# A change to a kernel

A Trainium2 kernel in Tile for eight cores. Each change is traced through the code before it is run; then its result is given, and at the end why.

## The inputs

From the reference program:

~~~python
D_MODEL = 1024
BATCH = 1
SEQ = 512
DEPTH = 2
N_BRANCH = 4
HEAD_DIM = 64
BRANCH_WIDTH = D_MODEL // N_BRANCH
N_HEADS = BRANCH_WIDTH // HEAD_DIM
NORM_EPS = 1e-6
RW_DECAY_LORA = 64
RW_AAA_LORA = 64
RW_GATE_LORA = 128
RW_DECAY_SCALE = 0.606531
RW_LN_EPS = 64e-5
SB_BLOCK = 128
RET_CHUNK = 128
RET_GN_EPS = 1e-5
ROPE_BASE = 10000.0
CONV_WIDTH = 31
CONV_LN_EPS = 1e-5
D_FF = 2816
N_EXPERTS = 8
TOP_K = 2
D_FF_EXPERT = 1408
MOE_BLOCK = 256
RW_IN = 3 * BRANCH_WIDTH + RW_DECAY_LORA + RW_AAA_LORA + RW_GATE_LORA
SB_IN = 3 * BRANCH_WIDTH
RET_IN = 4 * BRANCH_WIDTH
CONV_IN = 2 * BRANCH_WIDTH
N_IN = RW_IN + SB_IN + RET_IN + CONV_IN
MIX_SPLITS = [RW_IN, RW_IN + SB_IN, RW_IN + SB_IN + RET_IN]
RW_SPLITS = [BRANCH_WIDTH, 2 * BRANCH_WIDTH, 3 * BRANCH_WIDTH,
             3 * BRANCH_WIDTH + RW_DECAY_LORA, 3 * BRANCH_WIDTH + RW_DECAY_LORA + RW_AAA_LORA]
kernel_name = "hybrid_rwkv7_stickbreak_retnet_conformer_moe"
~~~

The reference program's inputs, by name, type and shape, before any split over the cores:

~~~text
x: bfloat16 [1, 512, 1024]
norm_mix: bfloat16 [2, 1024]
w_in: bfloat16 [2, 1024, 3328]
rw_mu: bfloat16 [2, 1024]
rw_w0: bfloat16 [2, 256]
rw_w2: bfloat16 [2, 64, 256]
rw_a0: bfloat16 [2, 256]
rw_a2: bfloat16 [2, 64, 256]
rw_g2: bfloat16 [2, 128, 256]
rw_k_k: bfloat16 [2, 256]
rw_k_a: bfloat16 [2, 256]
rw_r_k: bfloat16 [2, 4, 64]
rw_ln_w: bfloat16 [2, 256]
rw_ln_b: bfloat16 [2, 256]
sb_q_norm: bfloat16 [2, 64]
sb_k_norm: bfloat16 [2, 64]
ret_gn: bfloat16 [2, 256]
conv_dw: bfloat16 [2, 31, 256]
conv_b: bfloat16 [2, 256]
conv_ln_w: bfloat16 [2, 256]
conv_ln_b: bfloat16 [2, 256]
w_gate: bfloat16 [2, 4, 1024, 1024]
w_branch: bfloat16 [2, 4, 256, 1024]
w_out: bfloat16 [2, 1024, 1024]
norm_ffn: bfloat16 [2, 1024]
ffn_w1: bfloat16 [1, 1024, 2816]
ffn_w3: bfloat16 [1, 1024, 2816]
ffn_w2: bfloat16 [1, 2816, 1024]
router: bfloat16 [1, 1024, 8]
moe_w1: bfloat16 [1, 8, 1024, 1408]
moe_w3: bfloat16 [1, 8, 1024, 1408]
moe_w2: bfloat16 [1, 8, 1408, 1024]
~~~

## The kernel

This version passes the check below. Parts that the changes do not touch are left out, as marked.

~~~python
import numpy as np
import ml_dtypes
from concourse import mybir
import concourse.bass as bass
BF = mybir.dt.bfloat16
F32 = mybir.dt.float32
AF = mybir.ActivationFunctionType
OP = mybir.AluOpType
ALL = ("core_a", "core_b", "hbm")
GROUPS = [list(range(8))]
S = 512
D = 1024
def input_shard_spec():
    return {
        "w_gate": (None, None, None, ALL),
        "w_branch": (None, None, None, ALL),
        "w_out": (None, None, ALL),
        "ffn_w1": (None, None, ALL),
        "ffn_w3": (None, None, ALL),
        "ffn_w2": (None, ALL, None),
        "moe_w1": (None, ALL, None, None),
        "moe_w3": (None, ALL, None, None),
        "moe_w2": (None, ALL, None, None),
    }
def _consts():
# ... lines 26 to 33 left out
    def bd(n):
        return ((s // n) == (t // n)).astype(np.float32)
# ... lines 36 to 39 left out
    c["dup2"] = np.tile(np.eye(64), (2, 2)).astype(bf)
    c["id4"] = np.tile(np.eye(128), (1, 2)).astype(bf)
# ... lines 42 to 47 left out
    rot = np.concatenate([cs, cs, -sn, sn], 0).astype(np.float32)
# ... lines 49 to 80 left out
    c["iota"] = np.tile(np.arange(192, dtype=np.float32), (128, 1)).astype(bf)
    return c
def kernel(tc, ins, outs):
    nc = tc.nc
    V, A, G, T = nc.vector, nc.scalar, nc.gpsimd, nc.tensor
# ... lines 86 to 94 left out
    with tc.sbuf_pool(name="cst", bufs=1) as CP, tc.sbuf_pool(name="wt", bufs=1) as WP, \
# ... lines 96 to 99 left out
        def ps(shape=(128, 512), dt=F32, tag="po"):
            return (PR if tag == "pr" else PS).tile(list(shape), dt, name="bank_" + tag, tag=tag)
        def pr(shape=(128, 512), dt=F32):
            return ps(shape, dt, "pr")
        gate_to = [None]
        def wload(out, in_):
            d = nc.sync.dma_start(out=out, in_=in_)
            if gate_to[0]:
                tc.add_manual_dep(d.ins, gate_to[0], mybir.DependencyInfo(mybir.DependencyClass.Sync, mybir.DependencyReason.DATA),
                                  reason="after the exchange")
        def load(pool, name, shape, dt, src, tag=None):
            t_ = pool.tile(list(shape), dt, name=name, tag=tag or name, bufs=2 if tag == "wi" else 1)
            wload(t_[:], src)
            return t_
        def cload(name, dt, per_core=False):
            src = cd[name]
            shp = list(src.shape)
            if per_core:
                a = src[bass.ds(pid, 1)]
                return load(CP, "c_" + name, shp[1:], dt, a.rearrange("o p f -> (o p) f"))
            return load(CP, "c_" + name, shp, dt, src[:])
        xt = P.tile([128, 4, D], BF, name="xt", tag="big0")
# ... lines 122 to 124 left out
        identb = cload("ident", BF)
        pcol = {}
        nmb = CP.tile([128, 8], BF, name="nmb")
        nc.sync.dma_start(out=nmb[:], in_=ins["norm_mix"][0].rearrange("(j p) -> p j", p=128))
        for nm in ("norm_mix", "norm_ffn"):
            pcol[nm] = CP.tile([128, 2, 8], F32, name="pf_" + nm)
        V.tensor_copy(pcol["norm_mix"][:, 0], nmb[:])
        onesf = CP.tile([128, 1], F32, name="onesf")
        V.memset(onesf[:], 1.0)
        nhalf = CP.tile([128, 8], F32, name="nhalf")
        V.memset(nhalf[:], -0.5)
        onesb = CP.tile([128, 128], BF, name="onesb")
        V.memset(onesb[:], 1.0)
        w_in = ins["w_in"]
        COLS = [(0, 0, 64), (64, 256, 64), (128, 512, 64), (192, 1280, 64), (576, 2048, 64), (704, 1792, 64),
                (832, 1024, 64), (896, 2560, 64), (960, 1536, 64), (1024, 2304, 64)]
        def load_win_a(l):
            src = w_in[l].rearrange("(j p) c -> p j c", p=128)
            wi = WP.tile([128, 8, 1152], BF, name="wi", tag="wi", bufs=2)
            for dst, so, n in COLS[:2]:
                nc.sync.dma_start(out=wi[:, :, dst:dst + n], in_=src[:, :, bass.ds(h64 + so, n)])
            nc.sync.dma_start(out=wi[:, :, 256:512], in_=src[:, :, 768:1024])
            for dst, so, n in COLS[2:3]:
                nc.sync.dma_start(out=wi[:, :, dst:dst + n], in_=src[:, :, bass.ds(h64 + so, n)])
            return wi
        def load_win_b(l, wi, copy):
            src = w_in[l].rearrange("(j p) c -> p j c", p=128)
            for k, so in ((0, 2816), (1, 3072)):
                nc.sync.dma_start(out=wi[:, :, 1088 + 32 * k:1120 + 32 * k], in_=src[:, :, bass.ds(pid * 32 + so, 32)])
            for dst, so, n in COLS[3:]:
                nc.sync.dma_start(out=wi[:, :, dst:dst + n], in_=src[:, :, bass.ds(h64 + so, n)])
            wc = WP.tile([128, 8, 2, 4, 32], BF, name="wc")
            for s in range(4):
                copy(wc[:, :, :, s, :], wi[:, :, 1088:1152].rearrange("p j (k c) -> p j k c", k=2))
            for base in (576, 704):
                copy(wi[:, :, base + 64:base + 96], wi[:, :, base + 32:base + 64])
                copy(wi[:, :, base + 96:base + 128], wi[:, :, base:base + 32])
            return wc
        def load_merge(l):
            wg = WP.tile([128, 4, 8, 128], BF, name="wg")
            for i in range(4):
                wload(wg[:, i], ins["w_gate"][l, i].rearrange("(j p) c -> p j c", p=128))
            wb = WP.tile([128, 4, 4, 128], BF, name="wb")
            for i, base in ((0, 0), (1, 64), (2, 0), (3, 64)):
                wload(wb[base:base + 64, i], ins["w_branch"][l, i].rearrange("(h p) c -> p h c", p=64))
            wo = WP.tile([128, 8, 128], BF, name="wo")
            wload(wo[:], ins["w_out"][l].rearrange("(j p) c -> p j c", p=128))
            return wg, wb, wo
        def col(name, src, n, dyn=None, dup=False):
            f_ = CP.tile([128, 2], F32, name="pf_" + name)
            a = (src if dyn is None else src[:, bass.ds(dyn, n)]).rearrange("l c -> c l")
            for o in (0, 64)[:1 + dup]:
                nc.gpsimd.dma_start(out=f_[o:o + n, :], in_=a)
            pcol[name] = f_
        def mu_half(dst, off, n, dyn=True):
            mu = ins["rw_mu"]
            src = mu[:, bass.ds(h64g + off, n)] if dyn else mu[:, off:off + n]
            nc.gpsimd.dma_start(out=dst, in_=src.rearrange("l c -> c l"))
        def taps(l):
            for s in range(4):
                st = (30 - s) % 4
                n = 8 if s < 3 else 7
                src = ins["conv_dw"][l][st:31:4, bass.ds(pidg * 32, 32)]
                nc.gpsimd.dma_start(out=pcol["dw"][32 * s:32 * s + 32, l, 8 - n:8], in_=src.rearrange("m c -> c m"))
        def full(nm, l):
            nc.gpsimd.dma_start(out=pcol[nm][:, l], in_=ins[nm][l].rearrange("(j p) -> p j", p=128))
        def load_params_a():
            muf = CP.tile([128, 4, 2], F32, name="muf")
            omu = CP.tile([128, 4, 2], F32, name="omu")
            V.memset(muf[:], 0.0)
            pcol["mu"], pcol["omu"] = muf, omu
            mu_half(muf[0:64, 0, :], 0, 64)
            mu_half(muf[64:128, 0, :], 256, 64)
# ... lines 198 to 202 left out
            for nm in ("rw_w0", "rw_a0"):
                V.tensor_scalar(pcol[nm][0:64], pcol[nm][0:64], 0.5, None, op0=OP.mult)
            ka = CP.tile([64, 2], F32, name="omka")
            V.tensor_scalar(ka[:], pcol["rw_k_a"][0:64], -0.5, 1.0, op0=OP.mult, op1=OP.add)
            V.tensor_scalar(pcol["rw_k_a"][0:64], pcol["rw_k_a"][0:64], 0.5, None, op0=OP.mult)
            pcol["omka"] = ka
        def load_params_b():
            muf, omu = pcol["mu"], pcol["omu"]
            mu_half(muf[0:64, 1, :], 512, 64)
            mu_half(muf[:, 3, :], 896, 128, False)
            for q in (1, 3):
                V.tensor_scalar(omu[:, q], muf[:, q], -1.0, 1.0, op0=OP.mult, op1=OP.add)
            dwf = CP.tile([128, 2, 8], F32, name="dwf")
            V.memset(dwf[:], 0.0)
            pcol["dw"] = dwf
            taps(0)
        def load_params_c():
            col("conv_b", ins["conv_b"], 32, dyn=pidg * 32)
            col("sb_q_norm", ins["sb_q_norm"], 64)
            col("sb_k_norm", ins["sb_k_norm"], 64)
            col("rw_r_k", ins["rw_r_k"].rearrange("l h c -> l (h c)"), 64, dyn=h64g)
            for nm in ("rw_ln_w", "rw_ln_b", "ret_gn"):
                col(nm, ins[nm], 64, dyn=h64g)
            for nm in ("conv_ln_w", "conv_ln_b"):
                f_ = CP.tile([64, 2, 4], F32, name="pf_" + nm)
                for l in range(2):
                    nc.gpsimd.dma_start(out=f_[:, l], in_=ins[nm][l].rearrange("(j p) -> p j", p=64))
                pcol[nm] = f_
        def load_params_d():
            for nm in ("conv_ln_w", "conv_ln_b"):
                G.tensor_scalar(pcol[nm][:], pcol[nm][:], 0.5, None, op0=OP.mult)
        def load_params_e():
            full("norm_ffn", 0)
            full("norm_mix", 1)
            full("norm_ffn", 1)
            taps(1)
        def load_lora(l):
            w2 = WP.tile([128, 64], BF, name="rw2")
            a2 = WP.tile([128, 64], BF, name="ra2")
            g2 = WP.tile([128, 64], BF, name="rg2")
            wload(w2[0:64], ins["rw_w2"][l][:, bass.ds(h64, 64)])
            wload(a2[0:64], ins["rw_a2"][l][:, bass.ds(h64, 64)])
            wload(g2[:], ins["rw_g2"][l][:, bass.ds(h64, 64)])
            return w2, a2, g2
        def allgather(dst, src):
            with tc.collective(replica_groups=GROUPS, shared_outs=[dst[:]], sems=1) as cc:
                (rv,) = cc.sems
                inc = cc.remote_dma_broadcast_einops(dst[:], src[:], remote_sem=rv, repeat="R p f -> S p R f")
                cc.wait_inc(rv, inc, acquire=[dst[:]])
                return cc.triggers[-1].ins
        def alltoall(dst, src):
            with tc.collective(replica_groups=GROUPS, shared_outs=[dst[:]], sems=1) as cc:
                (rv,) = cc.sems
                inc = cc.remote_dma_broadcast_einops(dst[:], src[:], remote_sem=rv, rearrange="R p S f -> S p R f")
                cc.wait_inc(rv, inc, acquire=[dst[:]])
        pows = {}
        def rsqrt_cols(pool, src, n, nm):
            r = pool.tile([128, n], F32, name=nm)
            hi = pool.tile([128, n], BF, name=nm + "h")
            lo = pool.tile([128, n], BF, name=nm + "l")
            pows[nm] = G.tensor_tensor(r[:], src, nhalf[:, 0:n], op=OP.pow).ins
            V.tensor_copy(hi[:], r[:])
            V.tensor_tensor(lo[:], r[:], hi[:], op=OP.subtract)
            return hi, lo
        def bcast(out, parts, i0, n, m):
            for i in range(n):
                for k, r in enumerate(parts):
                    T.matmul(out[:, 128 * i:128 * i + 128], lhsT=r[:, i0 + i:i0 + i + 1].to_broadcast([128, m]), rhs=identb[:],
                             start=(k == 0), stop=(k == len(parts) - 1))
        RB = {"rf": 10, "sf": 4, "b1": 6, "rb": 12}
        def ring(tag, name, shape, dt=F32):
            return (R if tag[0] == "r" else F).tile(list(shape), dt, name=name, tag=tag, bufs=RB[tag])
        def t256(name, dt=F32, p=64, n=256):
            return ring("rf" if dt == F32 else "rb", name, [p, n], dt)
        xown = P.tile([128, S], F32, name="xown")
        hTp = P.tile([128, 8, S + 2], BF, name="hTp")
        V.memset(hTp[:, :, 0:2], 0.0)
        hT = hTp[:, :, 2:S + 2]
        zero1 = CP.tile([128, 1], F32, name="zero1")
        V.memset(zero1[:], 0.0)
        def first_norm():
            ss = P.tile([128, 4], F32, name="ss0")
            rs = P.tile([128, 4], F32, name="rs0")
            junk = P.tile([128, D], BF, name="junk", tag="big1")
            junk2 = P.tile([128, D], BF, name="junk2", tag="hid")
# ... lines 288 to 294 left out
            dg = F.tile([128, 4, 128], BF, name="dg0", tag="b1", bufs=RB["b1"])
            for b in range(4):
                V.tensor_scalar(dg[:, b], identb[:], rs[:, b:b + 1], None, op0=OP.mult)
            for j in range(8):
                p_ = pr() if j % 2 else ps()
                for b in range(4):
                    T.matmul(p_[:, 128 * b:128 * b + 128], lhsT=xt[:, b, 128 * j:128 * j + 128], rhs=dg[:, b], start=True, stop=True)
                if j % 2:
                    A.activation(hT[:, j], p_[:], AF.Copy, scale=pcol["norm_mix"][:, 0, j:j + 1])
                else:
                    V.tensor_scalar(hT[:, j], p_[:], pcol["norm_mix"][:, 0, j:j + 1], None, op0=OP.mult)
            p_ = ps((128, 512), BF)
            xo = P.tile([128, 4, 128], BF, name="xo", tag="send")
            V.tensor_copy(xo[:], xt[:, :, bass.ds(pidv * 128, 128)])
            for b in range(4):
                T.transpose(p_[:, 128 * b:128 * b + 128], xo[:, b], identb[:])
            V.tensor_copy(xown[:], p_[:])
            return pw.ins
        def row_rs(xg, nm):
            ss = P.tile([128, 4], F32, name=nm + "s")
            V.reduce_sum(ss[:], xg[:, :, S:S + 8].rearrange("p r (k b) -> p b r k", k=2), axis=mybir.AxisListType.XY)
            V.tensor_scalar(ss[:], ss[:], 1.0 / D, 1e-6, op0=OP.mult, op1=OP.add)
            rs = P.tile([128, 4], F32, name=nm)
            G.tensor_tensor(rs[:], ss[:], nhalf[:, 0:4], op=OP.pow)
            return rs
        def norm_from(xg, gain):
            rs = row_rs(xg, "nrs")
            rsb = P.tile([128, 4], BF, name="nrsb")
            V.tensor_copy(rsb[:], rs[:])
            xs = P.tile([128, 8, S], BF, name="xg2", tag="big2")
# ... lines 325 to 327 left out
            bcast(pb, (rsb,), 0, 4, 128)
            rr = ring("b1", "rr", [128, S], BF)
            A.activation(rr[:], pb[:], AF.Copy)
            for j in range(8):
                last = V.tensor_tensor(hT[:, j], xs[:, j], rr[:], op=OP.mult)
            return last
        def layer(l):
# ... lines 335 to 339 left out
            send = P.tile([128, S], BF, name="send", tag="send")
            mix = P.tile([128, 5632], BF, name="mix", tag="hid")
            def groupnorm(src, eps, nm, pool, yn, bank):
                st = pool.tile([128, 2, 6], F32, name=nm + "st")
                mv = pool.tile([128, 2, 2], F32, name=nm + "mv")
                rs = pool.tile([128, 2], F32, name=nm + "rs")
                for c in range(2):
                    V.bn_stats(st[:, c], src[:, c])
                for c in range(2):
                    V.bn_aggr(mv[:, c], st[:, c])
                V.tensor_scalar(rs[:], mv[:, :, 1], eps, None, op0=OP.add)
                pows[nm] = G.tensor_tensor(rs[:], rs[:], nhalf[:, 0:2], op=OP.pow).ins
                for c in range(2):
                    V.tensor_scalar(yn[:, c], src[:, c], mv[:, c, 0:1], rs[:, c:c + 1], op0=OP.subtract, op1=OP.mult)
                pT = bank((128, 256), BF)
                for c in range(2):
                    T.transpose(pT[0:64, 128 * c:128 * c + 128], yn[:, c], identb[:])
                return pT
            def projh(c0, m=128):
                p_ = pr()
                for j in range(8):
                    T.matmul(p_[0:m, 0:258], lhsT=wi[:, j, c0:c0 + m], rhs=hTp[:, j, bass.ds(o256, 258)], start=(j == 0), stop=(j == 7))
                return p_
            def proj(c0, m=128):
                p_ = ps()
                for j in range(8):
                    T.matmul(p_[0:m], lhsT=wi[:, j, c0:c0 + m], rhs=hT[:, j], start=(j == 0), stop=(j == 7))
                return p_
            def projq(c0):
                p_ = ps()
                for j in range(8):
                    T.matmul(p_[:, 0:256].rearrange("p (k i) -> p k i", k=4), lhsT=wi[:, j, c0:c0 + 128],
                             rhs=hT[:, j].rearrange("p (k i) -> p k i", k=4)[:, :, bass.ds(o64, 64)], start=(j == 0), stop=(j == 7))
                return p_
            def shifted(p_, n, idx, o):
                e = t256("sh", p=128)
                A.activation(e[0:n], p_[0:n, 2:258], AF.Copy, scale=pcol["omu"][0:n, idx, l:l + 1])
                V.scalar_tensor_tensor(o[0:n], p_[0:n, 1:257], pcol["mu"][0:n, idx, l:l + 1], e[0:n], op0=OP.mult, op1=OP.add)
                return o
            sbx = P.tile([128, 2048], F32, name="sbx", tag="big0")
            mtx = P.tile([128, 4096], BF, name="mtx", tag="big2")
            qs = sbx[0:64, 0:256]
            ks = sbx[0:64, 256:768]
            qn_ = sbx[0:64, 1540:1668].bitcast(BF)
            kn_ = sbx[0:64, 1668:1924].bitcast(BF)
            rk = shifted(projh(0), 128, 0, t256("rk", p=128))
# ... lines 386 to 388 left out
            kk0 = t256("kk0")
            V.tensor_scalar(kk0[:], k_, pcol["rw_k_k"][64:128, l:l + 1], None, op0=OP.mult)
            ksq0 = t256("ksq0")
            A.activation(ksq0[:], k_, AF.Square, scale=pcol["rw_k_k"][64:128, l:l + 1])
            tw = t256("tw", BF)
            A.activation(tw[0:64], wa[0:64], AF.Tanh)
            tw2 = t256("tw2", BF)
            V.tensor_copy(tw2[:], wa[64:128])
# ... lines 397 to 400 left out
            ss1 = R.tile([128, 2], F32, name="ss1")
            V.tensor_scalar(ss1[:], pn1[:, 0:2], 1e-24, None, op0=OP.max)
            vv = shifted(pvv, 64, 1, R.tile([64, 256], BF, name="vv"))
            vb = vv[:]
            gg = shifted(pgg, 128, 3, t256("gg", p=128))
            tg = R.tile([128, 256], BF, name="tg")
            A.activation(tg[:], gg[:], AF.Tanh, scale=0.5)
            rkk1 = rsqrt_cols(R, ss1[:], 2, "rs1")
            pz = pr()
            T.matmul(pz[0:64, 0:256], lhsT=w2t[0:64], rhs=tw[0:64], start=True, stop=True)
            mpz = T.matmul(pz[0:64, 256:512], lhsT=a2t[0:64], rhs=tw2[:], start=True, stop=True)
            lw = t256("lw")
            A.activation(lw[:], pz[0:64, 0:256], AF.Tanh, scale=0.5, bias=pc("rw_w0"))
            ta = t256("ta")
            A.activation(ta[:], pz[0:64, 256:512], AF.Tanh, scale=0.5, bias=pc("rw_a0"))
            V.tensor_scalar(lw[:], lw[:], -0.5 * 0.606531, -0.5 * 0.606531, op0=OP.mult, op1=OP.add)
            L_ = t256("L_")
# ... lines 418 to 424 left out
            Pi = t256("Pi")
            A.activation(Pi[:], L_[:], AF.Exp, scale=-1.0)
            Pp = t256("Pp")
            V.tensor_tensor(Pp[:], L_[:], lw[:], op=OP.subtract)
            exp_last = A.activation(Pp[:], Pp[:], AF.Exp)
            km = t256("km")
            G.tensor_scalar(km[:], ta[:], pc("rw_k_a"), pc("omka"), op0=OP.mult, op1=OP.add)
            kp = t256("kp")
            V.tensor_tensor(kp[:], k_, km[:], op=OP.mult)
            bb = t256("bb")
            V.scalar_tensor_tensor(bb[:], ta[:], 1.0, kk[:], op0=OP.add, op1=OP.mult)
            ar = R.tile([64, 2, 2, 128], BF, name="ar")
            be = t256("be", BF)
            V.tensor_tensor(ar[:, :, 0], v2(kk[:]), v2(Pp[:]), op=OP.mult)
            V.scalar_tensor_tensor(be[:], bb[:], 0.5, Pi[:], op0=OP.mult, op1=OP.mult)
            V.tensor_tensor(ar[:, :, 1], v2(r_), v2(Pc[:]), op=OP.mult)
            ke = t256("ke", BF)
            ke_last = V.tensor_tensor(ke[:], kp[:], Pi[:], op=OP.mult)
            pend = R.tile([64, 2], F32, name="pend")
            last_pool = G.tensor_copy(pend[:], v2(Pc[:])[:, :, 127])
            if l == 0:
                with tc.issue_after(last_pool.ins):
                    load_params_c()
            MT = mtx[:, 0:1024].rearrange("p (c q t) -> p c q t", c=2, q=4)
            xm = mtx[:, 1024:2048].rearrange("p (q c t) -> p q c t", q=4, c=2)
            tok = mtx[:, 2048:2560].rearrange("p (c q t) -> p c q t", c=2, q=4)
            pX = pr((128, 2, 128))
            for c in range(2):
                cs = slice(128 * c, 128 * c + 128)
                T.matmul(pX[:, c], lhsT=ar[:, c, 0], rhs=be[:, cs], start=True, stop=True)
            b2 = lambda nm: ring("rb", nm, [128, 2, 128], BF)
            b2c = lambda a, n=128: a.unsqueeze(1).to_broadcast([128, 2, n])
            pB, pK = pr(), pr()
            for p_, lh in ((pB, be), (pK, ke)):
                for c in range(2):
                    T.matmul(p_[:, 256 * c:256 * c + 256], lhsT=lh[:, 128 * c:128 * c + 128], rhs=ar[:, c].rearrange("p a t -> p (a t)"),
# ... lines 461 to 472 left out
            for c in range(2):
                cs = slice(128 * c, 128 * c + 128)
                for q, src in enumerate((ar[:, c, 0], vb[:, cs], ke[:, cs], be[:, cs])):
                    T.transpose(ptA[:, c, q], src, identb[0:64, 0:64])
            A.activation(tok[:, :, 0:3], ptA[:, :, 0:3], AF.Copy)
            A.activation(tok[:, :, 3], ptA[:, :, 3], AF.Copy, scale=-1.0)
            def mm2(lhs, rhs):
                p_ = pr((128, 2, 128))
                for c in range(2):
                    last_mm[0] = T.matmul(p_[:, c], lhsT=lhs[:, c], rhs=rhs[:, c], start=True, stop=True)
                return p_
            last_mm = [None]
            for q in range(3):
# ... lines 486 to 491 left out
                if q < 2:
                    A.activation(Xn[:], pn[:], AF.Copy)
                    A.activation(Xtn[:], pnt[:], AF.Copy)
                    X, Xt = Xn, Xtn
                if q == 0:
                    for q2 in range(1, 4):
                        V.tensor_tensor(xm[:, q2], pX[:], invm[:, q2].unsqueeze(1).to_broadcast([128, 2, 128]), op=OP.mult)
                p2, p1 = mm2(Yn, Tti), mm2(Tti, Yn)
                Ti, Tti = b2(f"Ti{q + 1}"), b2(f"Tti{q + 1}")
                V.tensor_copy(Tti[:], p2[:])
                A.activation(Ti[:], p1[:], AF.Copy)
                if q == 0:
                    pnv = pr((128, 2, 64))
# ... lines 505 to 507 left out
                    V.tensor_copy(anv[:, :, 0:64], tok[:, :, 0])
                    A.activation(anv[:, :, 64:128], pnv[:], AF.Copy)
            neu = last_mm[0].ins
            for q in range(1, 4):
                pq = mm2(xm[:, q], Tti)
                Q = b2("Q")
                A.activation(Q[:], pq[:], AF.Copy)
                p2 = mm2(Ti, Q)
                Ttn = b2(f"Ttm{q}")
# ... lines 517 to 529 left out
            phi = R.tile([64, 2, 64], BF, name="phi")
            V.tensor_tensor(phi[:], pf[0:64], v2(id4[0:64])[:, :, 0:64], op=OP.add)
            st1f = R.tile([64, 64], F32, name="st1f")
            st1 = R.tile([64, 64], BF, name="st1")
            se = R.tile([64, 64], BF, name="se")
# ... lines 535 to 544 left out
            pa_, pb_ = ps(), ps()
            with tc.issue_after(mpz.ins):
                for k, p_ in ((1, pb_), (0, pa_)):
                    for j in range(8):
                        T.matmul(p_[:], lhsT=wc[:, j, k].rearrange("p s c -> p (s c)"), rhs=hT[:, j], start=(j == 0), stop=(j == 7))
            th = ring("b1", "cth", [128, S], BF)
            with tc.issue_after(exp_last.ins):
                A.activation(th[:], pb_[:], AF.Tanh, scale=0.5)
            u0 = ring("b1", "u0", [128, S], BF)
            with tc.issue_after(ke_last.ins):
                V.scalar_tensor_tensor(u0[:], th[:], 1.0, pa_[:], op0=OP.add, op1=OP.mult)
            u4 = F.tile([128, 32 + S], BF, name="u4")
            dwl = F.tile([128, 8, 32], BF, name="dwl")
            with tc.issue_after(last_pool.ins):
                G.memset(u4[:, 0:36], 0.0)
                for m in range(8):
                    G.tensor_scalar(dwl[:, m], sel4[:], pcol["dw"][:, l, 7 - m:8 - m], None, op0=OP.mult)
                for s in range(4):
                    G.tensor_copy(u4[32 * s:32 * s + 32, 32 + s:32 + S], u0[32 * s:32 * s + 32, 0:S - s])
            pcv = ps()
            with tc.issue_after(neu):
                for m in range(8):
                    T.matmul(pcv[0:32], lhsT=dwl[:, m], rhs=u4[:, 32 - 4 * m:32 - 4 * m + S], start=(m == 0), stop=(m == 7))
            cw = ring("b1", "cw", [32, S], BF)
            A.activation(cw[:], pcv[0:32], AF.Identity, scale=0.5, bias=pcol["conv_b"][0:32, l:l + 1])
            pcw = ps((128, 8, 32), BF)
            for s in range(8):
                T.transpose(pcw[0:64, s], cw[:, 64 * s:64 * s + 64], identb[0:32, 0:32])
            cu = F.tile([64, 8, 32], BF, name="cu")
            V.tensor_copy(cu[:], pcw[0:64])
            cr = F.tile([64, 8, 32], BF, name="cr")
            alltoall(cr, cu)
            sg = R.tile([64, 8, 64], BF, name="sg")
# ... lines 578 to 581 left out
            E = R.tile([64, 2, 128], BF, name="E")
            V.tensor_tensor(E[:], pe[0:64], ar[:, :, 1], op=OP.add)
            V.tensor_scalar(tg[:], tg[:], 0.5, 0.5, op0=OP.mult, op1=OP.add)
            rkk = t256("rkk", BF)
            V.scalar_tensor_tensor(rkk[:], r_, pc("rw_r_k"), kp[:], op0=OP.mult, op1=OP.mult)
            pbg = pr()
            T.matmul(pbg[0:64, 0:256], lhsT=onesb[0:64, 0:64], rhs=rkk[:], start=True, stop=True)
# ... lines 589 to 591 left out
            gate = t256("gate", BF)
            A.activation(gate[:], pbg[0:64, 256:512], AF.Copy)
            glw = t256("glw")
            A.activation(glw[:], pbg[0:64, 256:512], AF.Copy, scale=pc("rw_ln_w"))
            s0 = R.tile([64, 64], BF, name="s0")
            s0_in = V.tensor_scalar(s0[:], sg[:, bass.ds((pidv // 2) * 2, 1), :].rearrange("p o k -> p (o k)"), flag[:], None, op0=OP.mult)
            pows["s0"] = s0_in.ins
            psC = pr((128, 64))
            T.matmul(psC[0:64], lhsT=phi[:, 0], rhs=s0[:], start=True, stop=True)
            s1 = R.tile([64, 64], BF, name="s1")
# ... lines 602 to 607 left out
            bg = t256("bg")
            V.scalar_tensor_tensor(bg[:], bon[:], pc("rw_ln_b"), gate[:], op0=OP.add, op1=OP.mult)
            pyT = groupnorm(py, 64e-5, "gy", R, ring("rb", "gy", [128, 2, 64], BF), pr)
            V.tensor_tensor(glw[:], pyT[0:64, 0:256], glw[:], op=OP.mult)
            V.tensor_tensor(send[0:64, 0:256], glw[:], bg[:], op=OP.add)
            rgt = ring("b1", "rgt", [64, 256], BF)
            pqg = projq(832)
            psk = proj(192, 64)
            qsq = ring("b1", "qsq", [64, 256], BF)
            A.activation(qsq[:], pqg[0:64, 0:256], AF.Square)
            ksq = ring("b1", "ksq", [64, 512], BF)
            A.activation(ksq[:], psk[0:64], AF.Square)
            A.activation(qs, pqg[0:64, 0:256], AF.Copy, scale=pc("sb_q_norm"))
            A.activation(rgt[:], pqg[64:128, 0:256], AF.Copy)
            A.activation(ks, psk[0:64], AF.Copy, scale=pc("sb_k_norm"))
            pn2 = ps((128, 8))
            for c in range(2):
                T.matmul(pn2[:, c:c + 1], lhsT=qsq[:, 128 * c:128 * c + 128], rhs=onesb[0:64, 0:1], start=True, stop=True)
            for c in range(4):
                T.matmul(pn2[:, 2 + c:3 + c], lhsT=ksq[:, 128 * c:128 * c + 128], rhs=onesb[0:64, 0:1], start=True, stop=True)
            ss2 = F.tile([128, 6], F32, name="ss2")
            V.tensor_scalar(ss2[:], pn2[:, 0:6], 1.0 / 64, 1e-6, op0=OP.mult, op1=OP.add)
            with tc.issue_after(sg_sent):
                rqk = rsqrt_cols(F, ss2[:], 6, "rs2")
            if l == 0:
                load_params_d()
            cst = R.tile([64, 6], F32, name="cst")
            cmv = R.tile([64, 2], F32, name="cmv")
            crf = cr[:].rearrange("p r c -> p (r c)")
            V.bn_stats(cst[:], crf)
            V.bn_aggr(cmv[:], cst[:])
            crs = R.tile([64, 1], F32, name="crs")
            V.tensor_scalar(crs[:], cmv[:, 1:2], 1e-5, None, op0=OP.add)
            with tc.issue_after(pows["rs2"]):
                G.tensor_tensor(crs[:], crs[:], nhalf[0:64, 0:1], op=OP.pow)
            prq = projq(704)
            rq2 = ring("b1", "rq2", [128, 256], BF)
            V.tensor_tensor(rq2[:], prq[:, 0:256], rotq[:], op=OP.mult)
            prs = ps()
            T.matmul(prs[:, 0:256], lhsT=dup2[:], rhs=rq2[:], start=True, stop=True)
            rq = ring("b1", "rq", [128, 256], BF)
            A.activation(rq[:], prs[:, 0:256], AF.Copy)
            prk = proj(576)
            rkr = ring("b1", "rkr", [128, S], BF)
            with tc.issue_after(s0_in.ins):
                V.tensor_tensor(rkr[:], prk[:], rot[:], op=OP.mult)
            pqb = ps()
            bcast(pqb[0:64], rqk, 0, 2, 64)
            V.tensor_tensor(qn_, qs, pqb[0:64, 0:256], op=OP.mult)
            pkb2 = ps()
            bcast(pkb2[0:64], rqk, 2, 4, 64)
            V.tensor_tensor(kn_, ks, pkb2[0:64], op=OP.mult)
            C = sbx[:, 768:1538]
            V.memset(C[:, 256:257], 1.0)
            V.memset(C[:, 769:770], 1.0)
            om = mix[:, 0:1536].bitcast(F32)
            at = mix[:, 1536:2304]
            for q, (o, n, co) in enumerate(((0, 256, 0), (256, 512, 257))):
                p_ = ps()
                T.matmul(p_[:, 0:n], lhsT=qn_[:, 128 * q:128 * q + 128], rhs=kn_[:, 0:n], start=True, stop=False)
                T.matmul(p_[:, 0:n], lhsT=identb[:], rhs=sbneg[:, o:o + n], start=False, stop=True)
                A.activation(om[:, o:o + n], p_[:, 0:n], AF.Tanh, scale=0.0625)
                with tc.issue_after(s0_in.ins):
                    V.tensor_scalar(om[:, o:o + n], om[:, o:o + n], -0.5, 0.5, op0=OP.mult, op1=OP.add)
                V.tensor_tensor_scan(C[:, co:co + n][:, ::-1], om[:, o:o + n][:, ::-1], zero1[:].to_broadcast([128, n]), 1.0, op0=OP.mult, op1=OP.add)
                V.tensor_tensor(at[:, o:o + n], C[:, co + 1:co + n + 1], C[:, co:co + n], op=OP.subtract)
            pvt = ps((128, 4, 128))
            for b in range(4):
                for j in range(8):
                    T.matmul(pvt[:, b], lhsT=hT[:, j, 128 * b:128 * b + 128], rhs=wi[:, j, 960:1088], start=(j == 0), stop=(j == 7))
            vt = mix[:, 3072:3584].rearrange("p (b c) -> p b c", b=4)
            A.activation(vt, pvt[:], AF.Copy)
            qoff = [0, 0, 128, 128]
            coff = [0, 256, 512, 640]
            qn = [256, 256, 128, 128]
            rs_ = mix[:, 2304:3072]
            for js, o, n in (((0, 1), 0, 512), ((2, 3), 512, 256)):
                p_ = ps()
                for j in js:
                    T.matmul(p_[:, coff[j] % 512:coff[j] % 512 + qn[j]], lhsT=rkr[:, 128 * j:128 * j + 128], rhs=rq[:, qoff[j]:256], start=True, stop=True)
                V.tensor_tensor(rs_[:, o:o + n], p_[:, 0:n], retd[:, o:o + n], op=OP.mult)
            pro = ps((128, 2, 64))
            for j in range(4):
                T.matmul(pro[:, 1], lhsT=rs_[:, coff[j] + qn[j] - 128:coff[j] + qn[j]], rhs=vt[:, j, 64:128], start=(j == 0), stop=(j == 3))
            for j in range(2):
                T.matmul(pro[:, 0], lhsT=rs_[:, coff[j]:coff[j] + 128], rhs=vt[:, j, 64:128], start=(j == 0), stop=(j == 1))
            cn = ring("b1", "cn", [64, 256], BF)
            V.tensor_scalar(cn[:], crf, cmv[:, 0:1], crs[:], op0=OP.subtract, op1=OP.mult)
            pct = ps((128, 4, 64), BF)
            for q in range(4):
                T.transpose(pct[0:64, q], cn[:, 64 * q:64 * q + 64], identb[0:64, 0:64])
            cht = ring("sf", "cht", [64, 2, 4, 64])
            ch, cth = cht[:, 0], cht[:, 1]
            V.tensor_tensor(ch, pct[0:64], pcol["conv_ln_w"][:, l].unsqueeze(2).to_broadcast([64, 4, 64]), op=OP.mult)
            V.tensor_tensor(ch, ch, pcol["conv_ln_b"][:, l].unsqueeze(2).to_broadcast([64, 4, 64]), op=OP.add)
            A.activation(cth, ch, AF.Tanh)
            V.scalar_tensor_tensor(send[64:128, 256:512].rearrange("p (q f) -> p q f", q=4), cth, 1.0, ch, op0=OP.add, op1=OP.mult)
            ptt = ps((128, 6, 128), BF)
            for j in range(6):
                T.transpose(ptt[:, j], at[:, 128 * j:128 * j + 128], identb[:])
            att = F.tile([128, 6, 128], BF, name="att")
            A.activation(att[:], ptt[:], AF.Copy)
            pso = ps()
            for q, js in ((0, (0, 1)), (1, (2, 3, 4, 5))):
                for j in js:
                    T.matmul(pso[0:64, 128 * q:128 * q + 128], lhsT=vt[:, j - js[0], 0:64], rhs=att[:, j], start=(j == js[0]), stop=(j == js[-1]))
            A.activation(send[64:128, 0:256], pso[0:64, 0:256], AF.Copy)
            tgt = ring("b1", "tgt", [64, 256], BF)
            A.activation(tgt[:], rgt[:], AF.Tanh, scale=0.5)
            V.scalar_tensor_tensor(tgt[:], tgt[:], 1.0, rgt[:], op0=OP.add, op1=OP.mult)
            V.tensor_scalar(tgt[:], tgt[:], pc("ret_gn"), 0.5, op0=OP.mult, op1=OP.mult)
            prT = groupnorm(pro, 1e-5, "gr", F, ring("b1", "gr", [128, 2, 64], BF), ps)
            V.tensor_tensor(send[0:64, 256:512], prT[0:64, 0:256], tgt[:], op=OP.mult)
            if l == 0:
                with tc.issue_after(pows["gy"]):
                    load_params_e()
            gts = []
            for i in range(4):
                p_ = PG.tile([128, 512], F32, name="bank_g", tag="pg")
                for j in range(8):
                    T.matmul(p_[:], lhsT=wg[:, i, j], rhs=hT[:, j], start=(j == 0), stop=(j == 7))
                g_ = mix[:, 3584 + 512 * i:4096 + 512 * i]
                A.activation(g_, p_[:], AF.Tanh, scale=0.5)
                gts.append(g_)
            rb = P.tile([128, 8, S], BF, name="rb", tag="big1")
            allgather(rb, send)
            mg = []
            for i in range(4):
                p_ = ps()
                pv_ = p_[:].rearrange("p (k b i) -> p b k i", k=4, b=2)
                for h in range(4):
# ... lines 739 to 747 left out
                    else:
                        T.matmul(p_[:].rearrange("p (s i) -> p s i", s=8), lhsT=wb[64:128, 3, h],
                                 rhs=rb[64:128, :, 256 + 64 * h:320 + 64 * h], start=(h == 0), stop=(h == 3))
                m_ = ring("sf", f"mg{i}", [128, S])
                V.scalar_tensor_tensor(m_[:], gts[i][:], 1.0, p_[:], op0=OP.add, op1=OP.mult)
                mg.append(m_)
            V.tensor_tensor(mg[0][:], mg[0][:], mg[1][:], op=OP.add)
            G.tensor_tensor(mg[2][:], mg[2][:], mg[3][:], op=OP.add)
            mb = ring("b1", "mb", [128, S], BF)
            V.tensor_tensor(mb[:], mg[0][:], mg[2][:], op=OP.add)
            rm = P.tile([128, 8, S], BF, name="rm", tag="big0")
# ... lines 759 to 763 left out
        def send_x(final=False):
            n = S if final else S + 8
            xb = P.tile([128, S + 8], BF, name="xb")
            if not final:
                sq = ring("b1", "xsq", [128, S], BF)
                A.activation(sq[:], xown[:], AF.Square)
                p_ = pr((128, 4))
# ... lines 771 to 773 left out
            if not final:
                V.tensor_copy(xb[:, S:S + 4], p_[:])
                V.tensor_tensor(xb[:, S + 4:S + 8], p_[:], xb[:, S:S + 4], op=OP.subtract)
            xg = P.tile([128, 8, n], BF, name="xg", tag="big0")
            allgather(xg, xb[:, 0:n])
            return xg
        def ffn(w1, w3, w2, nf):
            nt = (nf + 127) // 128
            hid = P.tile([128, nt, S], BF, name="hid", tag="hid")
            for f in range(nt):
                m = min(128, nf - 128 * f)
                p1, p3 = ps(), ps()
                for j in range(8):
                    T.matmul(p1[0:m], lhsT=w1[:, j, 128 * f:128 * f + m], rhs=hT[:, j], start=(j == 0), stop=(j == 7))
                for j in range(8):
                    T.matmul(p3[0:m], lhsT=w3[:, j, 128 * f:128 * f + m], rhs=hT[:, j], start=(j == 0), stop=(j == 7))
                th = ring("sf", "fth", [128, S])
                A.activation(th[0:m], p1[0:m], AF.Tanh, scale=0.5)
                V.scalar_tensor_tensor(th[0:m], th[0:m], 1.0, p1[0:m], op0=OP.add, op1=OP.mult)
                V.tensor_tensor(hid[0:m, f], th[0:m], p3[0:m], op=OP.mult)
            sx = P.tile([128, 8, S], BF, name="sx", tag="big1")
            for c in range(8):
# ... lines 796 to 799 left out
                if c % 2:
                    A.activation(sx[:, c], p_[:], AF.Copy)
                else:
                    V.tensor_copy(sx[:, c], p_[:])
            rx = P.tile([128, 8, S], BF, name="rx", tag="big2")
            alltoall(rx, sx)
            p_ = ps()
            for r in range(8):
                T.matmul(p_[:], lhsT=identb[:], rhs=rx[:, r], start=(r == 0), stop=(r == 7))
            V.scalar_tensor_tensor(xown[:], p_[:], 0.5, xown[:], op0=OP.mult, op1=OP.add)
        CAP = 192
        def moe(xg, rt2, w1, w3, w2):
            xtok = P.tile([128, 4, D], BF, name="xtok", tag="big1")
# ... lines 813 to 825 left out
            t4 = lambda nm, dt=F32: P.tile([128, 4], dt, name=nm)
            t48 = lambda nm: P.tile([128, 4, 8], F32, name=nm)
# ... lines 828 to 851 left out
            cnt = P.tile([128, 1], mybir.dt.int32, name="cnt")
# ... lines 853 to 861 left out
            sx = P.tile([128, 8, S], BF, name="sx", tag="big0")
            gain = pcol["norm_ffn"]
            def experts(s0, n, first):
                nt = 11
                hid = P.tile([128, 5632], BF, name="mhid", tag="hid")
# ... lines 867 to 869 left out
                xy = P.tile([128, 4096], BF, name="mxy", tag="big2")
                Xg = xy[:, 0:8 * n].rearrange("p (j c) -> p j c", j=8)
                Y = xy[:, 2048:4096].rearrange("p (t c) -> p t c", t=2)
                pos_ = pos
                if s0:
                    pos_ = P.tile([128, 4], F32, name="pos_")
# ... lines 876 to 930 left out
            rx = P.tile([128, 8, S], BF, name="rx", tag="big2")
# ... lines 932 to 937 left out
        wi = load_win_a(0)
# ... lines 939 to 949 left out
        rot = cload("rot", F32)
        rotq = cload("rotq", F32, True)
        retd = cload("retd", BF, True)
        flag = cload("flag", F32, True)
        sel4 = CP.tile([128, 32], F32, name="sel4")
# ... lines 955 to 962 left out
        fw = WP.tile([128, 8704], BF, name="fw", tag="mw1")
# ... lines 964 to 971 left out
        wi = load_win_a(1)
# ... lines 973 to 989 left out
        rtf = CP.tile([128, 8, 8], F32, name="rtf")
        rt2 = CP.tile([128, 8, 16], BF, name="rt2")
# ... lines 992 to 997 left out
        ot = P.tile([128, 4, D], BF, name="ot", tag="big1")
# ... lines 999 to 1008 left out
~~~

## The check

Each version is built for the chip and then run in the instruction-level simulator with its race detector on. The run must end, and the outputs must be finite and agree with the reference within bounds. A version can fail by a data race, a semaphore race, a deadlock, NaN or inf, wrong values, a read of memory that it has not written, or a refusal by the build. The simulator fills memory that was never written with NaN and refuses most reads of bytes that still belong to an earlier tile. Tile gives a tile its slot at its first write; tiles of one tag take their slots in the order in which the code first writes them, while other ready work may be reordered; a deadlock over slots is found when the kernel is built.

## Change 1, to the kernel above

~~~diff
--- before.py
+++ after.py
@@ -229,7 +229,7 @@
                     nc.gpsimd.dma_start(out=f_[:, l], in_=ins[nm][l].rearrange("(j p) -> p j", p=64))
                 pcol[nm] = f_
         def load_params_d():
-            for nm in ("conv_ln_w", "conv_ln_b"):
+            for nm in ("conv_ln_w", "conv_ln_b", "ret_gn"):
                 G.tensor_scalar(pcol[nm][:], pcol[nm][:], 0.5, None, op0=OP.mult)
         def load_params_e():
             full("norm_ffn", 0)
@@ -445,6 +445,7 @@
             if l == 0:
                 with tc.issue_after(last_pool.ins):
                     load_params_c()
+                    load_params_d()
             MT = mtx[:, 0:1024].rearrange("p (c q t) -> p c q t", c=2, q=4)
             xm = mtx[:, 1024:2048].rearrange("p (q c t) -> p q c t", q=4, c=2)
             tok = mtx[:, 2048:2560].rearrange("p (c q t) -> p c q t", c=2, q=4)
@@ -618,8 +619,20 @@
             ksq = ring("b1", "ksq", [64, 512], BF)
             A.activation(ksq[:], psk[0:64], AF.Square)
             A.activation(qs, pqg[0:64, 0:256], AF.Copy, scale=pc("sb_q_norm"))
-            A.activation(rgt[:], pqg[64:128, 0:256], AF.Copy)
+            A.activation(rgt[:], pqg[64:128, 0:256], AF.Copy, scale=pc("ret_gn"))
+            tgt = ring("b1", "tgt", [64, 256], BF)
+            A.activation(tgt[:], pqg[64:128, 0:256], AF.Tanh, scale=0.5)
+            V.scalar_tensor_tensor(tgt[:], tgt[:], 1.0, rgt[:], op0=OP.add, op1=OP.mult)
             A.activation(ks, psk[0:64], AF.Copy, scale=pc("sb_k_norm"))
+            prq = projq(704)
+            pvt = ps((128, 4, 128))
+            for b in range(4):
+                for j in range(8):
+                    T.matmul(pvt[:, b], lhsT=hT[:, j, 128 * b:128 * b + 128], rhs=wi[:, j, 960:1088], start=(j == 0), stop=(j == 7))
+            vt = mix[:, 3072:3584].rearrange("p (b c) -> p b c", b=4)
+            A.activation(vt, pvt[:], AF.Copy)
+            rq2 = ring("b1", "rq2", [128, 256], BF)
+            V.tensor_tensor(rq2[:], prq[:, 0:256], rotq[:], op=OP.mult)
             pn2 = ps((128, 8))
             for c in range(2):
                 T.matmul(pn2[:, c:c + 1], lhsT=qsq[:, 128 * c:128 * c + 128], rhs=onesb[0:64, 0:1], start=True, stop=True)
@@ -629,8 +642,6 @@
             V.tensor_scalar(ss2[:], pn2[:, 0:6], 1.0 / 64, 1e-6, op0=OP.mult, op1=OP.add)
             with tc.issue_after(sg_sent):
                 rqk = rsqrt_cols(F, ss2[:], 6, "rs2")
-            if l == 0:
-                load_params_d()
             cst = R.tile([64, 6], F32, name="cst")
             cmv = R.tile([64, 2], F32, name="cmv")
             crf = cr[:].rearrange("p r c -> p (r c)")
@@ -640,23 +651,31 @@
             V.tensor_scalar(crs[:], cmv[:, 1:2], 1e-5, None, op0=OP.add)
             with tc.issue_after(pows["rs2"]):
                 G.tensor_tensor(crs[:], crs[:], nhalf[0:64, 0:1], op=OP.pow)
-            prq = projq(704)
-            rq2 = ring("b1", "rq2", [128, 256], BF)
-            V.tensor_tensor(rq2[:], prq[:, 0:256], rotq[:], op=OP.mult)
             prs = ps()
             T.matmul(prs[:, 0:256], lhsT=dup2[:], rhs=rq2[:], start=True, stop=True)
             rq = ring("b1", "rq", [128, 256], BF)
             A.activation(rq[:], prs[:, 0:256], AF.Copy)
             prk = proj(576)
             rkr = ring("b1", "rkr", [128, S], BF)
-            with tc.issue_after(s0_in.ins):
-                V.tensor_tensor(rkr[:], prk[:], rot[:], op=OP.mult)
+            V.tensor_tensor(rkr[:], prk[:], rot[:], op=OP.mult)
             pqb = ps()
             bcast(pqb[0:64], rqk, 0, 2, 64)
-            V.tensor_tensor(qn_, qs, pqb[0:64, 0:256], op=OP.mult)
+            with tc.issue_after(s0_in.ins):
+                V.tensor_tensor(qn_, qs, pqb[0:64, 0:256], op=OP.mult)
             pkb2 = ps()
             bcast(pkb2[0:64], rqk, 2, 4, 64)
             V.tensor_tensor(kn_, ks, pkb2[0:64], op=OP.mult)
+            cn = ring("b1", "cn", [64, 256], BF)
+            V.tensor_scalar(cn[:], crf, cmv[:, 0:1], crs[:], op0=OP.subtract, op1=OP.mult)
+            pct = ps((128, 4, 64), BF)
+            for q in range(4):
+                T.transpose(pct[0:64, q], cn[:, 64 * q:64 * q + 64], identb[0:64, 0:64])
+            cht = ring("sf", "cht", [64, 2, 4, 64])
+            ch, cth = cht[:, 0], cht[:, 1]
+            V.tensor_tensor(ch, pct[0:64], pcol["conv_ln_w"][:, l].unsqueeze(2).to_broadcast([64, 4, 64]), op=OP.mult)
+            V.tensor_tensor(ch, ch, pcol["conv_ln_b"][:, l].unsqueeze(2).to_broadcast([64, 4, 64]), op=OP.add)
+            A.activation(cth, ch, AF.Tanh)
+            V.scalar_tensor_tensor(send[64:128, 256:512].rearrange("p (q f) -> p q f", q=4), cth, 1.0, ch, op0=OP.add, op1=OP.mult)
             C = sbx[:, 768:1538]
             V.memset(C[:, 256:257], 1.0)
             V.memset(C[:, 769:770], 1.0)
@@ -671,12 +690,6 @@
                     V.tensor_scalar(om[:, o:o + n], om[:, o:o + n], -0.5, 0.5, op0=OP.mult, op1=OP.add)
                 V.tensor_tensor_scan(C[:, co:co + n][:, ::-1], om[:, o:o + n][:, ::-1], zero1[:].to_broadcast([128, n]), 1.0, op0=OP.mult, op1=OP.add)
                 V.tensor_tensor(at[:, o:o + n], C[:, co + 1:co + n + 1], C[:, co:co + n], op=OP.subtract)
-            pvt = ps((128, 4, 128))
-            for b in range(4):
-                for j in range(8):
-                    T.matmul(pvt[:, b], lhsT=hT[:, j, 128 * b:128 * b + 128], rhs=wi[:, j, 960:1088], start=(j == 0), stop=(j == 7))
-            vt = mix[:, 3072:3584].rearrange("p (b c) -> p b c", b=4)
-            A.activation(vt, pvt[:], AF.Copy)
             qoff = [0, 0, 128, 128]
             coff = [0, 256, 512, 640]
             qn = [256, 256, 128, 128]
@@ -691,17 +704,6 @@
                 T.matmul(pro[:, 1], lhsT=rs_[:, coff[j] + qn[j] - 128:coff[j] + qn[j]], rhs=vt[:, j, 64:128], start=(j == 0), stop=(j == 3))
             for j in range(2):
                 T.matmul(pro[:, 0], lhsT=rs_[:, coff[j]:coff[j] + 128], rhs=vt[:, j, 64:128], start=(j == 0), stop=(j == 1))
-            cn = ring("b1", "cn", [64, 256], BF)
-            V.tensor_scalar(cn[:], crf, cmv[:, 0:1], crs[:], op0=OP.subtract, op1=OP.mult)
-            pct = ps((128, 4, 64), BF)
-            for q in range(4):
-                T.transpose(pct[0:64, q], cn[:, 64 * q:64 * q + 64], identb[0:64, 0:64])
-            cht = ring("sf", "cht", [64, 2, 4, 64])
-            ch, cth = cht[:, 0], cht[:, 1]
-            V.tensor_tensor(ch, pct[0:64], pcol["conv_ln_w"][:, l].unsqueeze(2).to_broadcast([64, 4, 64]), op=OP.mult)
-            V.tensor_tensor(ch, ch, pcol["conv_ln_b"][:, l].unsqueeze(2).to_broadcast([64, 4, 64]), op=OP.add)
-            A.activation(cth, ch, AF.Tanh)
-            V.scalar_tensor_tensor(send[64:128, 256:512].rearrange("p (q f) -> p q f", q=4), cth, 1.0, ch, op0=OP.add, op1=OP.mult)
             ptt = ps((128, 6, 128), BF)
             for j in range(6):
                 T.transpose(ptt[:, j], at[:, 128 * j:128 * j + 128], identb[:])
@@ -712,10 +714,6 @@
                 for j in js:
                     T.matmul(pso[0:64, 128 * q:128 * q + 128], lhsT=vt[:, j - js[0], 0:64], rhs=att[:, j], start=(j == js[0]), stop=(j == js[-1]))
             A.activation(send[64:128, 0:256], pso[0:64, 0:256], AF.Copy)
-            tgt = ring("b1", "tgt", [64, 256], BF)
-            A.activation(tgt[:], rgt[:], AF.Tanh, scale=0.5)
-            V.scalar_tensor_tensor(tgt[:], tgt[:], 1.0, rgt[:], op0=OP.add, op1=OP.mult)
-            V.tensor_scalar(tgt[:], tgt[:], pc("ret_gn"), 0.5, op0=OP.mult, op1=OP.mult)
             prT = groupnorm(pro, 1e-5, "gr", F, ring("b1", "gr", [128, 2, 64], BF), ps)
             V.tensor_tensor(send[0:64, 256:512], prT[0:64, 0:256], tgt[:], op=OP.mult)
             if l == 0:
~~~

### Trace

1. The diff, hunk by hunk.
 - `load_params_d`: its loop gains `"ret_gn"`, so `pcol["ret_gn"][:]` is multiplied by 0.5 in place on GpSimd.
 - The `l == 0` block after `last_pool`: `load_params_d()` is called right after `load_params_c()`, inside `tc.issue_after(last_pool.ins)`.
 - The projection block: `rgt` is evacuated with `scale=pc("ret_gn")`; `tgt` is made here from PSUM `pqg[64:128]`; `prq`, `pvt`, `vt` and `rq2` move up (tags `po`, `b1`, buffer `mix` 3072:3584).
 - The later `load_params_d()` call goes; the old `prq`/`rq2` go.
 - `issue_after(s0_in.ins)` moves from `rkr` to `qn_`.
 - `cn`, `pct`, `cht` and the write of `send[64:128, 256:512]` move ahead of `C`; their old places and the old `pvt` and `tgt` blocks go.

2. The new operand of `load_params_d`. The two old tiles come from `f_ = CP.tile([64, 2, 4], F32, name="pf_" + nm)`, filled by `out=f_[:, l]` for l = 0 and l = 1. That covers 64 partitions by 8 values, so `pcol[nm][:]` was fully written for them. The new name comes from a different maker: `col(nm, ins[nm], 64, dyn=h64g)` in the loop over `("rw_ln_w", "rw_ln_b", "ret_gn")`.

3. Inside `col`: `f_ = CP.tile([128, 2], F32, name="pf_" + name)` is 128 partitions by 2 floats. The write loop is `for o in (0, 64)[:1 + dup]: nc.gpsimd.dma_start(out=f_[o:o + n, :], in_=a)`. For `ret_gn`, `dup` keeps its default False, so the slice is `[:1]`, the tuple is `(0,)`, and there is one trip: o = 0, n = 64, writing `f_[0:64, :]`. No trip has o = 64. Partitions 64 to 127 receive nothing.

4. Question: does the new instruction stay within 0:64? It is `G.tensor_scalar(pcol[nm][:], pcol[nm][:], 0.5, None, op0=OP.mult)`. With `[:]` on a [128, 2] tile, input and output each cover partitions 0 to 127. First trip `conv_ln_w`: 64 partitions, all written. Second, `conv_ln_b`: the same. Third and last, `ret_gn`: 128 partitions, of which 64 to 127 are unwritten.

5. Could another line write the upper half first? The tile is created inside `col` under the name `pf_ret_gn`, in a pool with `bufs=1`, and no printed line memsets it. Compare `V.memset(muf[:], 0.0)` and `V.memset(dwf[:], 0.0)`, which precede partial fills, and `pcol[nm][0:64]` for `rw_w0` and `rw_a0`, where a scaling is confined to 64 partitions. The only printed writer of `pcol["ret_gn"]` is the one DMA, and `load_params_c` runs immediately before `load_params_d`, which leaves no place for an unseen writer between them. So 64 partitions by 2 floats of never-written memory are read, holding the simulator's NaN fill.

6. Does the order against the DMA matter? Tile tracks the read after write on the tile, so the scaling waits for the DMA into 0:64. That closes the race question for the lower half; it does nothing for the upper half, which has no producer to wait for.

7. Would the NaN spread? `pc` is defined on a left-out line, but its use with 64-partition operands such as `tgt[:]` implies `[0:64]`. The NaN products are written back only to rows 64 to 127. The outputs may therefore be clean, yet the read itself is the offence, and it happens on every schedule in layer 0.

8. Arithmetic of the gate. Before: (tanh(g/2) + 1) · g · gn · 0.5. After: `rgt` = g · (0.5 gn) and `tgt` = (tanh(g/2) + 1) · `rgt`. These are equal apart from rounding to bf16. `load_params_d` runs once, for l == 0, and scales both columns, so layer 1 sees the same factor.

9. `A.activation(rgt[:], pqg[64:128, 0:256], AF.Copy, scale=pc("ret_gn"))` takes its data from partitions 64 to 127 of PSUM and its scalar probably from 0 to 63 of SBUF. The Trainium skill page "ScalarE: Activation LUTs" allows a per-partition pointer scale; it does not say that its start must equal the input's. This stays an open minor doubt. The Tanh reads the same bank on the same engine, so no two engines collide in it.

10. Ring `b1`, six slots, in order of first write: `cth`, `u0`, `cw`, `qsq`, `ksq`, `rgt`, `tgt`, `rq2`, `rq`, `rkr`, `cn`, `gr`. `tgt` needs `cth` dead: its reader `u0` is earlier. `rq2` needs `u0` dead: the `u4` copies are earlier. The `qsq` and the `ksq` matmuls into `pn2` both precede `rkr` and `cn` in the code. `rgt` is last read by the `tgt` multiply, ahead of `gr` in the code. The last read of `tgt`, into `send`, precedes `mb` in the code. No cycle.

11. PSUM tag `po`: its count is on a left-out line. The live tiles added ahead of `pn2` are `prq`, freed by the `rq2` multiply, and `pvt`, freed by the `vt` copy. Neither reader depends on `pn2` or anything later, so the slots come free whatever the count. `pvt` is 4 × 128 × 4 = 2048 bytes, one bank.

12. The moved exchange reads. `cn` still reads `crf`, `cmv` and `crs`, all made above it, and `cr` is acquired in `alltoall`. The write to `send[64:128, 256:512]` is disjoint from the other three quarters and still precedes `allgather(rb, send)`. Moving the queue edge from `rkr` to `qn_` removes only an ordering hint: `rkr` reads `prk` and `rot`, which are tracked. `vt` at `mix` 3072:3584 overlaps neither `om` (0:1536), `at` (1536:2304) nor `rs_` (2304:3072).

13. Weighing. The certain fault is the GpSimd read of all 128 partitions of `pf_ret_gn` when only 0 to 63 were loaded. It is met early in layer 0, before the rearranged projections. The doubt of step 9 is weaker and the other moves close. The forecast is a failure for reading memory never written.

Verdict before the run: it reads memory that it has not written, or goes out of bounds (chance of passing: 7 in 100).

### Result

The version read memory that it had not written, or went out of bounds.

~~~text
concourse.bass_interp.WorkerFailure: Worker process crashed during simulation: 1 (exit code 1), 2 (exit code 1), 3 (exit code 1), 4 (exit code 1), 5 (exit code 1), 6 (exit code 1), 7 (exit code 1), 8 (exit code 1)
Worker 1 raised RuntimeError: Attempt to read data for sbuf tensor pf_ret_gn_461 (id: 97) accessed memory that's partially uninitialized
(The other workers' errors are in this exception's `raised`, and on stderr.)
~~~

## Trying a fix

Step 4 found it: `pcol[nm][:]` spans all 128 partitions of `pf_ret_gn_461` (id 97), while `col` filled 0 to 63, hence "partially uninitialized" from worker 1. Bounding the scaling to `[0:64]` covers the loaded rows and the whole of both 64-partition convolution tiles.

~~~diff
--- before.py
+++ after.py
@@ -231,5 +231,5 @@
         def load_params_d():
             for nm in ("conv_ln_w", "conv_ln_b", "ret_gn"):
-                G.tensor_scalar(pcol[nm][:], pcol[nm][:], 0.5, None, op0=OP.mult)
+                G.tensor_scalar(pcol[nm][0:64], pcol[nm][0:64], 0.5, None, op0=OP.mult)
         def load_params_e():
             full("norm_ffn", 0)
~~~

The scaling now reads only rows 0 to 63, all loaded by `load_params_c`, and the gate keeps its factor 0.5. No tile, slot or semaphore is added. What could still show is a fault hidden behind the first: the PSUM input at 64 with a scale that likely starts at 0, or the unprinted count of `po` banks under the moved blocks. The build got past slot allocation already, so the count of `po` banks weighs little. Chance of passing: 88 in 100.

The patched version passed the check.

The run confirms that the bounded read ends the refusal and that no later fault hid behind it in the check; the patched version was not run on a chip. The patch cures the fault by touching exactly the rows that `col` loads. It gives up no part of the change. The forecast's start partition for the scale and its `po` count rest on left-out lines, as it says.

## Why change 1 failed

The rule, that a read of unwritten bytes is refused, comes from the check and the message. Before the change `ret_gn` was not scaled in place, and the two names in the loop had `[64, 2, 4]` tiles with both layers loaded, so `[:]` was safe for them.

On a chip (not run) the multiply would take stale bytes in rows 64 to 127 and write them back there. The GPSIMD page has each core work on its own partitions, so rows 0 to 63 are unaffected. The printed use of `pc("ret_gn")` feeds 64-partition operands, likely rows 0 to 63, so only the checker objects.

The trace in hindsight. The forecast before the run was right. Steps 3 to 5 decided it, and they hold. Step 9's doubt, a `scale` from `pc("ret_gn")` beside input `pqg[64:128, 0:256]`, is settled for the check only: the patched version keeps that line and passes. Step 11's missing slot count for tag `po` is settled the same way. Steps 7 and 9 guessed that `pc` selects rows 0 to 63, since its definition is left out.

To carry over. When a loop that applies `[:]` to named tiles gains a name, find the maker of the new tile and compare the partitions and columns it allocates with those that its loads and memsets fill.
